# A change to a kernel

A Trainium2 kernel in raw Bass. Each change is traced through the code before it is run; then its result is given, and at the end why.

## The inputs

From the reference program:

~~~python
D_MODEL = 1024
BATCH = 1
SEQ = 512
DEPTH = 1
D_MIX = D_MODEL
EPS = 1e-6
GLA_HEADS = 4
GLA_DK = D_MODEL // 32
GLA_DV = D_MODEL // 16
GLA_QK = GLA_HEADS * GLA_DK
GLA_W = GLA_HEADS * GLA_DV
GLA_RANK = 16
GLA_TAU = 16.0
GLA_CHUNK = 64
FNET_GROUPS = 4
FNET_DG = D_MODEL // 16
FNET_W = FNET_GROUPS * FNET_DG
MLA_HEADS = 8
MLA_NOPE = D_MODEL // 16
MLA_ROPE = D_MODEL // 32
MLA_V = D_MODEL // 16
MLA_Q_RANK = D_MODEL // 4
MLA_KV_RANK = D_MODEL // 8
MLA_W = MLA_HEADS * MLA_V
ROPE_THETA = 10000.0
Q_BLOCK = 128
IN_SPLITS = (GLA_QK, GLA_QK, GLA_W, GLA_W, GLA_RANK, GLA_RANK, FNET_W, MLA_Q_RANK, MLA_KV_RANK, MLA_ROPE)
IN_WIDTH = GLA_QK * 2 + GLA_W * 2 + GLA_RANK * 2 + FNET_W + MLA_Q_RANK + MLA_KV_RANK + MLA_ROPE
N_GROUPS = 4
EXPERTS_PER_GROUP = 8
N_EXPERTS = N_GROUPS * EXPERTS_PER_GROUP
TOP_K = 2
D_EXPERT = D_MODEL // 4
kernel_name = "hybrid_gla_fnet_mla_hmoe_encoder"
~~~

The reference program's inputs, by name, type and shape:

~~~text
x: float32 [1, 512, 1024]
positions: int32 [1, 512]
norm1_g: float32 [1, 1024]
w_in: float32 [1, 1024, 1472]
gla_wa_f: float32 [1, 16, 128]
gla_ba_f: float32 [1, 128]
gla_wa_b: float32 [1, 16, 128]
gla_ba_b: float32 [1, 128]
gla_norm_g: float32 [1, 64]
fnet_w: float32 [1, 4, 64, 64]
mla_q_norm_g: float32 [1, 256]
mla_w_uq: float32 [1, 256, 768]
mla_kv_norm_g: float32 [1, 128]
mla_w_ukv: float32 [1, 128, 1024]
w_out: float32 [1, 1024, 1024]
norm2_g: float32 [1, 1024]
moe_w_rg: float32 [1, 1024, 4]
moe_b_rg: float32 [1, 4]
moe_w_re: float32 [1, 1024, 32]
moe_b_re: float32 [1, 32]
moe_w_gate: float32 [1, 32, 1024, 256]
moe_w_up: float32 [1, 32, 1024, 256]
moe_w_down: float32 [1, 32, 256, 1024]
final_norm_g: float32 [1024]
~~~

## The kernel

This version passes the check below. Parts that the changes do not touch are left out, as marked.

~~~python
from contextlib import ExitStack
import numpy as np
import concourse.bass as bass
from concourse import mybir
F32 = mybir.dt.float32
I32 = mybir.dt.int32
ALU = mybir.AluOpType
ACT = mybir.ActivationFunctionType
AX = mybir.AxisListType.X
P = 128
D = 1024
S = 512
T = S // P
C = D // P
EPS = 1e-6
GQ, GK, GV, GG, GA, FU, CQ, CKV, KR, W_IN = 0, 128, 256, 512, 768, 800, 1056, 1312, 1440, 1472
GH, GDK, GDV, TAU, CHUNK = 4, 32, 64, 16.0, 64
NCH = S // CHUNK
FREQ = S // 2 + 1
MH, NOPE, ROPE, MV = 8, 64, 32, 64
QD = NOPE + ROPE
HALF = ROPE // 2
NG, EPG, NE, DE = 4, 8, 32, 256
BLOCK = 64
RING = 4
FIRST = RING + 3
PAIRS = NE // 2
OVB = S // BLOCK
STACK, ONE_UP, SMALL = 65, 65 + NG + NE, 65 + NG + NE + BLOCK
EMPTY = 4096.0
NBIG = -1.0e30
MAGIC = 12582912.0
TWO_PI_PARTS = (6.28125, 0.0019350051879882812, 3.019916e-07, -1.9551e-11)
def psum_plan():
    plan, fills, frees = {}, [0] * 8, [0] * 8
    def use(key, bank, readers=1, fill=1):
        fills[bank] += fill
        before = frees[bank]
        frees[bank] += readers
        plan[key] = (bank, fills[bank], before, frees[bank])
    turn = [0]
    def ring(key, readers=1):
        use(key, turn[0] % 8, readers)
        turn[0] += 1
# ... lines 45 to 96 left out
    def late(key):
        use(key, 2 + turn[0] % 6)
        turn[0] += 1
    for step in OUT_ORDER:
# ... lines 101 to 103 left out
        elif step[0] not in ("pick", "norm"):
# ... lines 105 to 110 left out
OUT_ORDER = [("out", 0, 0), ("out", 0, 1), ("out", 1, 0), ("T", 0), ("norm", 0), ("out", 1, 1), ("Lf", 0),
# ... lines 112 to 114 left out
def attention_order():
    steps = []
    for i in range(T * MH + 5):
        if i < T * MH:
            steps.append(("S", i))
        if i == 2:
            steps += [("mT", c) for c in range(4)]
        if i >= 6 and i % 2 == 0:
            steps.append(("AV", (i - 6) // 2))
        if 0 <= i - 3 < T * MH:
            steps.append(("PT", i - 3))
    return steps
def shape_constants():
# ... lines 128 to 139 left out
    tri = np.stack([j < i, np.ones((P, P), bool)], axis=1)
# ... lines 141 to 151 left out
    rank = np.tile(np.arange(NE) - 100.0, (P, 1))
    return {"c_rank": rank.astype(f), "c_ident": np.eye(P, dtype=f), "c_dft": dft.astype(f), "c_chan": chan.astype(f),
            "c_mask": mask.astype(np.int32), "c_tri": tri.astype(f), "c_small": small.astype(f)}
def encoder_kernel(nc, d, out):
    ctx = ExitStack()
    with ctx:
        def sb(name, shape, dt=F32):
            return ctx.enter_context(nc.sbuf_tensor(name, shape, dt))
        def sem(name):
            return ctx.enter_context(nc.semaphore(name))
        PLAN, FILLS, FREES = psum_plan()
# ... lines 163 to 169 left out
        x2_d = nc.dram_tensor("x_scratch", (S, D), F32, kind="Internal").ap()
        list_d = nc.dram_tensor("list_scratch", (NE * S, 2), F32, kind="Internal").ap()
        y_d = nc.dram_tensor("y_scratch", (2 * S, D), F32, kind="Internal").ap()
        y_rows = y_d.rearrange("t (h n) -> (t h) n", h=2)
        X = sb("X", [P, T, D])
        MIX = sb("MIX", [P, T, D])
        XT = sb("XT", [P, C * S])
        WO = sb("WO", [P, C * D])
        EW = sb("EW", [P, RING, 3, C * DE])
        G = sb("G", [P, 5632])
        ident = sb("ident", [P, P])
        mask = sb("mask", [P, 2, P], I32)
        tri = sb("tri", [P, 2, P])
# ... lines 183 to 195 left out
        wts = sb("wts", [P, T, 2])
# ... lines 197 to 203 left out
        nmax = sb("nmax", [P, 1], I32)
        def view(region, start, shape):
            n = 1
            for s in shape:
                n *= s
            ap = region[:, start:start + n]
            if len(shape) == 1:
                return ap
            names = "abcd"[:len(shape)]
            return ap.rearrange(f"p ({' '.join(names)}) -> p {' '.join(names)}",
                                **{k: s for k, s in zip(names[1:], shape[1:])})
# ... lines 215 to 220 left out
        AB = view(WO, 4096, (2, 2, S))
# ... lines 222 to 231 left out
        V = view(ew01, 8192, (T, MH * MV))
# ... lines 233 to 278 left out
        Y = view(G, 2560, (2, 512))
# ... lines 280 to 290 left out
        rt = view(G, 160, (T, 14, NE))
        mska = view(G, 2048, (T, NE))
        oh = view(G, 2176, (T, 2, NE))
        lst = G[0:NE, 2048:2304]
        lv = view(G, 4352, (3, NE))
        ovl = view(G, 4448, (8,))
        ov_g = sb("ov_g", [P, 1], I32)
# ... lines 298 to 301 left out
        banks = [ctx.enter_context(nc.psum_tensor(f"bank{b}", [P, 512], F32)) for b in range(8)]
# ... lines 303 to 348 left out
        held_done = sem("held_done")
        SQ2, SQ3 = T + 2 * T + GH, 3 * T + 2 * T + GH
        neg_max = sem("neg_max")
        wr_scaled = sem("wr_scaled")
        x2_stored = sem("x2_stored")
        logit_ready = sem("logit_ready")
        rexp_ready = sem("rexp_ready")
        picks_ready = sem("picks_ready")
        dest_ready = sem("dest_ready")
        list_filled = sem("list_filled")
        fill_ready = sem("fill_ready")
        scattered = sem("scattered")
        list_loaded = sem("list_loaded")
        idx_ready = sem("idx_ready")
        nmax_ready = sem("nmax_ready")
        xg_landed = [sem(f"xg_landed{s}") for s in range(2)]
        sel_ready = sem("sel_ready")
        sel4_ready = sem("sel4_ready")
        row_ready = sem("row_ready")
        early_idx = sem("early_idx")
        xg_scaled = sem("xg_scaled")
        pick_done = sem("pick_done")
        picked = sem("picked")
        gu_landed = [sem(f"gu_landed{s}") for s in range(FIRST)]
        dn_landed = [sem(f"dn_landed{s}") for s in range(FIRST)]
        xe_full = sem("xe_full")
        xe_ready = sem("xe_ready")
        gu_full = sem("gu_full")
        silu_done = sem("silu_done")
        hg_ready = sem("hg_ready")
        hT_full = sem("hT_full")
# ... lines 380 to 404 left out
        def open_bank(key):
            b, _, before, _ = PLAN[key]
            if before:
                nc.tensor.wait_ge(bank_free[b], before)
            return banks[b]
        def close_bank(ins, key):
            ins.then_inc(bank_full[PLAN[key][0]], 1)
        def filled(eng, key):
            b, full, _, _ = PLAN[key]
            eng.wait_ge(bank_full[b], full)
            return banks[b]
        def free_bank(ins, key):
            ins.then_inc(bank_free[PLAN[key][0]], 1)
        def drained(eng, key):
            b, _, _, after = PLAN[key]
            eng.wait_ge(bank_free[b], after)
        def linker(eng, chain):
            count = [0]
            def link(ins):
                count[0] += 1
                ins.then_inc(chain, 1)
                eng.wait_ge(chain, count[0])
            return link
        N_CONSTS = 13
        block = ctx.enter_context(nc.Block())
        @block.sync
        def _(sp):
            sp.dma_start(small[:, :], d["c_small"]).then_inc(first_landed, 16)
            sp.dma_start(posi[:, :],
                         d["positions"].rearrange("b (t p) -> p (b t)", p=P),
                         allow_slow_non_contiguous=True).then_inc(first_landed, 16)
            sp.dma_start(ident[:, :], d["c_ident"]).then_inc(first_landed, 16)
            sp.dma_start(gain1[:, :], d["norm1_g"][0].rearrange("(p c) -> p c", c=C)).then_inc(first_landed, 16)
            for t in range(T):
# ... lines 439 to 446 left out
            for dst, src in ((ba[:, 0:1], d["gla_ba_f"].rearrange("l n -> n l")),
# ... lines 448 to 452 left out
                             (mask[:, :, :], d["c_mask"]),
                             (tri[:, :, :], d["c_tri"]),
                             (rank[:, :], d["c_rank"]),
                             (wr[:, :, 0:NG], d["moe_w_rg"][0].rearrange("(p c) n -> p c n", c=C)),
# ... lines 457 to 481 left out
            def load_gate_up(place, e):
                one = isinstance(e, int)
                for w, src in enumerate((w_gate_v, w_up_v)):
                    sp.dma_start(gu_at[place][:, w * C * DE:(w + 1) * C * DE],
                                 src[e] if one else src[e].rearrange("e p n -> p (e n)")).then_inc(gu_landed[place], 16)
            def load_down(place, e):
                one = isinstance(e, int)
                sp.dma_start(dn_at[place].rearrange("p (c n) -> p c n", c=2),
                             w_down_v[e] if one else w_down_v[e].rearrange("e p c n -> p (e c) n")).then_inc(dn_landed[place], 16)
# ... lines 491 to 504 left out
                if t == T - 1:
                    for u in range(T):
                        for n in range(2):
                            drained(sp, ("out", u, n))
                    load_gate_up(RING + 1, RING + 1)
                    load_down(RING, RING)
                for n in range(2):
                    drained(sp, ("out", t, n))
                sp.dma_start(x2_d[t * P:(t + 1) * P, :], X[:, t, :]).then_inc(x2_stored, 16)
            for t in range(T):
                drained(sp, ("Lf", t))
            load_gate_up(RING + 2, RING + 2)
            sp.wait_ge(pick_done, 1)
            sp.wait_ge(x2_stored, 16 * T)
            load_down(RING + 2, RING + 2)
            sp.wait_ge(nmax_ready, 1)
            load_down(RING + 1, RING + 1)
            sp.wait_ge(gu_full, 1)
            load_gate_up(0, FIRST)
            sp.wait_ge(gu_full, 2)
            load_gate_up(1, FIRST + 1)
            sp.wait_ge(y_full, 1)
            load_down(0, FIRST)
            for e in range(FIRST + 2, NE):
                sp.wait_ge(gu_full, e - FIRST + 1)
                load_gate_up(e % FIRST, e)
                sp.wait_ge(y_full, e - FIRST)
                load_down((e - 1) % FIRST, e - 1)
            sp.wait_ge(y_full, NE - FIRST)
            load_down((NE - 1) % FIRST, NE - 1)
            sp.wait_ge(xe_full, NE)
# ... lines 536 to 538 left out
            sp.dma_start(gfb, d["final_norm_g"].partition_broadcast(P)).then_inc(gf_landed, 16)
            sp.wait_ge(nmax_ready, 1)
            sp.wait_ge(y_full, NE)
            with sp.If(sp.value_load(nmax[0:1, 0:1]) > BLOCK):
                with sp.Fori(0, NE) as e:
                    with sp.Fori(0, OVB) as k:
# ... lines 545 to 557 left out
            for t in range(T):
                sp.wait_ge(out_ready, t + 1)
                sp.dma_start(out_v[:, t, :], X[:, t, :]).then_inc(out_stored, 16)
            sp.wait_ge(out_stored, 16 * T)
        @block.tensor
        def _(pe):
            pe.wait_ge(first_landed, 64)
            for t in range(T):
                pe.wait_ge(x_landed[t], 16)
                for c in range(C):
                    if t == 0:
                        open_bank(("xT", c))
                    mm = pe.transpose(banks[PLAN[("xT", c)][0]][:, t * P:(t + 1) * P], X[:, t, c:D:C], ident[:, :])
                    if t == T - 1:
                        close_bank(mm, ("xT", c))
            def by_feature(key, col, width):
                ps = open_bank(key)
                for c in range(C):
                    mm = pe.matmul(ps[0:width, :], w_in_sb[:, c, col:col + width], xnT[:, c, :],
                                   start=(c == 0), stop=(c == C - 1))
                close_bank(mm, key)
            def by_token(key, t, col, width):
                ps = open_bank(key)
                for c in range(C):
                    mm = pe.matmul(ps[:, 0:width], xnT[:, c, t * P:(t + 1) * P], w_in_sb[:, c, col:col + width],
                                   start=(c == 0), stop=(c == C - 1))
                close_bank(mm, key)
            pe.wait_ge(win_landed[1], 16)
            ps = open_bank(("pT", 1))
            for c in range(C):
                drained(pe, ("xT", c))
# ... lines 589 to 592 left out
            ps = open_bank("R")
            close_bank(pe.matmul(ps[:, :], ones, rdiag, start=True, stop=True), "R")
            by_feature(("pT", 2), GK, 128)
            pe.wait_ge(win_landed[0], 16)
# ... lines 597 to 601 left out
            for t in range(T):
                by_token(("ckr", t), t, CKV, 160)
                by_token(("ucq", t), t, FU, 512)
                if t == 0:
                    pe.wait_ge(gate_w_landed, 16 * 8)
                    drained(pe, ("pT", 0))
                    for dd in range(2):
                        ps = open_bank(("z", dd))
                        close_bank(pe.matmul(ps[:, :], wa[:, dd, :], gaT[:, :], start=True, stop=True), ("z", dd))
            pe.wait_ge(win_landed[2], 16)
            for t in range(T):
# ... lines 613 to 615 left out
            for t in range(T):
                mm = pe.transpose(ps[:, t * P:(t + 1) * P], ckr[:, t, 0:128], ident[:, :])
            close_bank(mm, "ckvT")
            for c in range(2):
                ps = open_bank(("cqT", c))
                for t in range(T):
                    mm = pe.transpose(ps[:, t * P:(t + 1) * P], ucq[:, t, 256 + c:512:2], ident[:, :])
                close_bank(mm, ("cqT", c))
            drained(pe, "ckvT")
            pe.wait_ge(mla_w_landed, 32)
            for h in range(0, MH, 2):
                ps = open_bank(("kT", h))
                for u in range(2):
                    mm = pe.matmul(ps[NOPE * u:NOPE * (u + 1), :], w_ukv[:, h + u, 0:NOPE], ckvT, start=True, stop=True)
                close_bank(mm, ("kT", h))
            for t in range(T):
                ps = open_bank(("V", t))
                close_bank(pe.matmul(ps[:, :], ckvT[:, t * P:(t + 1) * P], w_ukv[:, :, NOPE:],
                                     start=True, stop=True), ("V", t))
            pe.wait_ge(kr_rot, 1)
            ps = open_bank("krT")
            for t in range(T):
                mm = pe.transpose(ps[0:QD, t * P:(t + 1) * P], krp[:, t, :], ident[:, :])
            close_bank(mm, "krT")
            drained(pe, ("cqT", 0))
# ... lines 641 to 657 left out
            for i in range(2):
                for blk in range(2):
                    at = (2 * i + blk) * P
                    mm = pe.matmul(ps[:, at:at + P], chan[:, i, :], fw[:, blk, :], start=True, stop=True)
            close_bank(mm, "M")
            for i in range(4):
# ... lines 664 to 673 left out
            for dd in range(2):
                ps = open_bank(("kendT", dd))
                for t in range(T):
                    mm = pe.transpose(ps[:, t * P:(t + 1) * P], gexp[:, dd, 0, t * P:(t + 1) * P], ident[:, :])
                close_bank(mm, ("kendT", dd))
            for dd in range(2):
                drained(pe, ("kendT", dd))
                for odd in range(2):
                    ps = open_bank(("kv", dd, odd))
                    rows = slice(CHUNK * odd, CHUNK * odd + CHUNK)
                    for t in range(T):
                        for h in range(GH):
                            mm = pe.matmul(ps[GDK * h:GDK * (h + 1), t * GDV:(t + 1) * GDV],
                                           kend_tok[rows, dd, t, GDK * h:GDK * (h + 1)],
                                           vg[rows, t, GDV * h:GDV * (h + 1)], start=True, stop=True)
                    close_bank(mm, ("kv", dd, odd))
            pe.wait_ge(q_diag_ready, 2 * GH)
            for t in range(T):
                for dd in range(2):
                    ps = open_bank(("att", t, dd))
                    close_bank(pe.matmul(ps[:, :], kinv[:, dd, t * P:(t + 1) * P],
                                         q_diag[:, dd, t].rearrange("p h n -> p (h n)"), start=True, stop=True),
                               ("att", t, dd))
            pe.wait_ge(q_rot, T)
            for h in range(MH):
                ps = open_bank(("qT", h))
                for t in range(T):
                    mm = pe.transpose(ps[0:QD, t * P:(t + 1) * P], qs[:, t, h, :], ident[:, :])
                close_bank(mm, ("qT", h))
            pe.wait_ge(state_diag_ready, 2 * GH)
            for t in range(T):
# ... lines 705 to 707 left out
                for h in range(GH):
                    pe.matmul(ps[:, h * GDV:(h + 1) * GDV], att[:, t, h, :], vg[:, t, GDV * h:GDV * (h + 1)],
                              start=(h == 0), stop=False, skip_group_check=True)
                for dd in range(2):
                    for u in range(2):
                        n = 2 * t + u
                        if n != (0 if dd == 0 else NCH - 1):
                            mm = pe.matmul(ps[CHUNK * u:CHUNK * (u + 1), 0:GH * GDV],
                                           qdec[:, dd, n * CHUNK:(n + 1) * CHUNK],
                                           state_diag[:, dd, n].rearrange("p h v -> p (h v)"),
                                           start=False, stop=False, skip_group_check=True)
                close_bank(mm, ("o", t))
            pe.wait_ge(krope_copied, 16 * (MH - 1))
# ... lines 721 to 726 left out
            for kind, i in attention_order():
                if kind == "S":
                    ps = open_bank(("S", i))
                    tq, h = i // MH, i % MH
                    close_bank(pe.matmul(ps[:, :], qT[0:QD, h, tq * P:(tq + 1) * P], kT[0:QD, h, :],
                                         start=True, stop=True), ("S", i))
                elif kind == "mT":
                    if i == 0:
# ... lines 735 to 738 left out
                    for t in range(T):
                        mm = pe.transpose(ps[:, t * P:(t + 1) * P], MIX[:, t, i * P:(i + 1) * P], ident[:, :])
                    close_bank(mm, ("mT", i))
                elif kind == "PT":
                    pe.wait_ge(norm_ready, i + 1)
                    ps = open_bank(("PT", i))
                    for kc in range(T):
                        mm = pe.transpose(ps[:, kc * P:(kc + 1) * P], probs[:, i % 4, kc * P:(kc + 1) * P], ident[:, :])
                    close_bank(mm, ("PT", i))
                else:
# ... lines 749 to 767 left out
            for step in OUT_ORDER:
# ... lines 769 to 776 left out
                elif kind == "T":
                    drained(pe, ("out", t, 0))
                    drained(pe, ("out", t, 1))
                    for q in range(2):
                        ps = open_bank(("x2T", t, q))
                        for j in range(4):
                            c = 4 * q + j
                            mm = pe.transpose(ps[:, j * P:(j + 1) * P], X[:, t, c:D:C], ident[:, :])
                        close_bank(mm, ("x2T", t, q))
                elif kind == "Lf":
                    drained(pe, ("x2T", t, 0))
                    drained(pe, ("x2T", t, 1))
                    ps = open_bank(step)
                    for c in range(C):
                        half = slice(64 * (c % 2), 64 * (c % 2) + 64)
                        mm = pe.matmul(ps[half, 0:P], wr[:, c, :], xnT[:, c, t * P:(t + 1) * P],
                                       start=(c < 2), stop=(c >= C - 2))
                    close_bank(mm, step)
                elif kind == "L":
                    drained(pe, ("Lf", t))
                    ps = open_bank(step)
                    close_bank(pe.matmul(ps[:, 0:NG + NE], lf[t % 2], small[:, STACK:ONE_UP], start=True, stop=True), step)
                elif kind == "pick":
                    pe.wait_ge(sel_ready, 2 * t + 2)
                    drained(pe, ("out", t, 0))
                    drained(pe, ("out", t, 1))
                    if t == 0:
                        for i in range(T * MH - 3, T * MH):
                            drained(pe, ("S", i))
                    for n in range(2):
                        mm = pe.matmul(banks[n][:, :], sel0[:, t].rearrange("p e s -> p (e s)"),
                                       X[:, t, n * 512:(n + 1) * 512], start=(t == 0), stop=(t == T - 1))
                    if t == T - 1:
                        mm.then_inc(pick_done, 1)
                elif kind == "pos":
                    pe.wait_ge(picks_ready, t + 1)
                    ps = open_bank(step)
                    for u in range(t + 1):
                        mm = pe.matmul(ps[:, 0:NE], tri[:, 1 if u < t else 0, :], mska[:, u, :],
                                       start=(u == 0), stop=(u == t))
                    close_bank(mm, step)
            def tokens(pair, half):
                for j in range(4):
                    mm = pe.transpose(banks[half][:, j * P:(j + 1) * P], xg[pair % 2][:, 4 * half + j:D:C], ident[:, :])
                return mm
            pe.wait_ge(sel4_ready, T)
            for pair in (1, 2):
                ps = open_bank(("ids", pair))
                for t in range(T):
                    mm = pe.matmul(ps[:, 0:2], sel4[:, t, 2 * pair - 2:2 * pair].rearrange("p e s -> p (e s)"),
                                   lrow[:, t, 0, :], start=(t == 0), stop=(t == T - 1))
                close_bank(mm, ("ids", pair))
                if pair == 1:
                    pe.wait_ge(picked, 2)
                    for half in range(2):
                        tokens(0, half).then_inc(xe_full, 1)
            ps = open_bank("count")
            for u in range(T):
                mm = pe.matmul(ps[:, 0:NE], tri[:, 1, :], mska[:, u, :], start=(u == 0), stop=(u == T - 1))
            close_bank(mm, "count")
            def gate_up(place, par, buf):
                bank = banks[2 + par]
                wv = gu_at[place].rearrange("p (w c n) -> p w c n", w=2, c=C)
                for c in range(C):
                    for m in range(2):
                        mm = pe.matmul(bank[BLOCK * m:BLOCK * (m + 1), 0:2 * P].rearrange("p (w n) -> p w n", w=2),
                                       xeT[:, buf, c, par * BLOCK:(par + 1) * BLOCK],
                                       wv[:, :, c, m * P:(m + 1) * P], start=(c == 0), stop=(c == C - 1))
                return mm
            def transpose_h(par):
                return pe.transpose(banks[6 + par][:, 0:P], hg[:, par], ident[:, :])
            def down(place, par):
                bank = banks[4 + par]
                wv = dn_at[place].rearrange("p (c n) -> p c n", c=2)
                for m in range(2):
                    for q in range(2):
                        mm = pe.matmul(bank[BLOCK * q:BLOCK * (q + 1), :], hT[:, par, m, :],
                                       wv[:, m, q * 512:(q + 1) * 512], start=(m == 0), stop=(m == 1))
                return mm
            def next_tokens(pair, half):
                pe.wait_ge(xg_scaled, pair)
                pe.wait_ge(xe_ready, 2 * pair - 1 + half)
                tokens(pair, half).then_inc(xe_full, 1)
            def expert(e):
                par, (place, loads) = e % 2, place_of(e)
                pe.wait_ge(gu_landed[place], loads * 32)
                pe.wait_ge(xe_ready, e + 2 - par)
                if e >= 2:
                    pe.wait_ge(hg_ready, e - 1)
                gate_up(place, par, e // 2 % 2).then_inc(gu_full, 1)
                if e == 1:
                    pe.wait_ge(list_loaded, 32)
                    ps = open_bank("listT")
                    pe.transpose(ps[:, 0:NE], lst[:, 0::2], ident[0:NE, 0:NE])
                    close_bank(pe.transpose(ps[:, NE:2 * NE], lst[:, 1::2], ident[0:NE, 0:NE]), "listT")
                    drained(pe, "count")
                    last_down(0)
                    for half in range(2):
                        next_tokens(1, half)
                if 2 <= e < NE - 2:
                    next_tokens(e // 2 + 1, par)
                if e >= 2:
                    last_down(e - 1)
                pe.wait_ge(hg_ready, e + 1)
                if e < 2:
                    drained(pe, ("ids", e + 1))
                else:
                    pe.wait_ge(hT_ready, e - 1)
                if e == 1:
                    drained(pe, "listT")
                transpose_h(par).then_inc(hT_full, 1)
            def last_down(e):
                place, loads = place_of(e)
                pe.wait_ge(dn_landed[place], loads * 16)
                pe.wait_ge(hT_ready, e + 1)
                if e >= 2:
                    pe.wait_ge(y_ready, e - 1)
                down(place, e % 2).then_inc(y_full, 1)
            def place_of(e):
                return e % FIRST, e // FIRST + 1
            for t in range(T):
                drained(pe, ("pos", t))
# ... lines 899 to 901 left out
            last_down(NE - 1)
            pe.wait_ge(nmax_ready, 1)
            pe.wait_ge(y_ready, NE)
            with pe.If(pe.value_load(nmax[0:1, 0:1]) > BLOCK):
                pe.nop().then_inc(ov_y, 1)
                with pe.Fori(0, NE * OVB) as n:
                    pe.wait_ge(ov_sc, n + 1)
                    for c in range(C):
                        mm = pe.transpose(banks[c // 4][:, c % 4 * P:(c % 4 + 1) * P], ovx[:, c:D:C], ident[:, :])
                    mm.then_inc(ov_xt, 1)
                    pe.wait_ge(ov_w, n * 48 + 48)
# ... lines 913 to 919 left out
        def _(act):
            link = linker(act, act_chain)
            norms = [0]
            def root_guess(dst, src):
                norms[0] += 1
                act.wait_ge(var_ready, norms[0])
                link(act.activation(dst, src, ACT.Ln))
                act.activation(dst, dst, ACT.Exp, scale=-0.5).then_inc(guess_ready, 1)
            act.preload_act_table_set("natural_log_exp_and_others")
            def square_x(t):
                act.wait_ge(x_landed[t], 16)
                act.activation(junk, X[:, t, :], ACT.Square, accum_out=stat[:, t:t + 1]).then_inc(squares_ready, 1)
                act.wait_ge(squares_ready, t + 1)
# ... lines 933 to 945 left out
            def copy_ckr(t):
                ps = filled(act, ("ckr", t))
                free_bank(act.activation(ckr[:, t, :], ps[:, 0:160], ACT.Copy, scale=stat[:, 8 + t:9 + t]), ("ckr", t))
                drained(act, ("ckr", t))
                act.activation(squares_out[:, 0:128], ckr[:, t, 0:128], ACT.Square, accum_out=stat[:, 20 + t:21 + t]).then_inc(squares_ready, 1)
                act.wait_ge(squares_ready, T + 2 * t + 1)
                drained(act, ("ucq", t))
                act.activation(squares_out, ucq[:, t, 256:512], ACT.Square, accum_out=stat[:, 16 + t:17 + t]).then_inc(squares_ready, 1)
                act.wait_ge(squares_ready, T + 2 * t + 2)
# ... lines 955 to 1075 left out
            for c in range(4, C):
                ins = act.activation(xeT[:, 0, c], banks[1][:, (c - 4) * P:(c - 3) * P], ACT.Copy, scale=gain2[:, c:c + 1])
            ins.then_inc(xe_ready, 1)
            def expert(e):
                act.wait_ge(gu_full, e + 1)
                if e >= 2:
                    act.wait_ge(hg_ready, e - 1)
                act.activation(hs[:, e % 2], banks[2 + e % 2][:, 0:P], ACT.Silu).then_inc(silu_done, 1)
            def copy_tokens(pair, half):
                act.wait_ge(xe_full, 2 * pair + half + 1)
                act.activation(xeT[:, pair % 2, 4 * half:4 * half + 4],
                               banks[half][:, :].rearrange("p (j s) -> p j s", j=4), ACT.Copy).then_inc(xe_ready, 1)
            for e in range(NE):
                expert(e)
                if e == 0:
                    act.wait_ge(scattered, 16 * 2 * T)
                    for i in range(2):
                        act.dma_start(lst[:, i * P:(i + 1) * P],
                                      list_d.rearrange("(e s) o -> e (s o)", e=NE)[:, 0:2 * BLOCK]).then_inc(list_loaded, 16)
                if e == 1:
                    copy_tokens(1, 0)
                    copy_tokens(1, 1)
                if 2 <= e < NE - 2:
                    copy_tokens(e // 2 + 1, e % 2)
            act.wait_ge(nmax_ready, 1)
            act.wait_ge(y_ready, NE)
            with act.If(act.value_load(nmax[0:1, 0:1]) > BLOCK):
                with act.Fori(0, NE * OVB) as n:
                    act.wait_ge(ov_xt, n + 1)
                    for half in range(2):
                        act.activation(xeT[:, 0, 4 * half:4 * half + 4],
# ... lines 1107 to 1116 left out
        def _(dve):
            link = linker(dve, dve_chain)
            norms = [0]
            def variance(dst, ss, n):
                dve.tensor_scalar(dst, ss, 1.0 / n, EPS, ALU.mult, ALU.add).then_inc(var_ready, 1)
                norms[0] += 1
            def refine(guess, var, tmp, count=None):
                dve.wait_ge(guess_ready, count or norms[0])
                link(dve.tensor_tensor(tmp, guess, guess, ALU.mult))
                link(dve.scalar_tensor_tensor(tmp, tmp, -0.5, var, ALU.mult, ALU.mult))
                link(dve.scalar_tensor_tensor(guess, tmp, 1.5, guess, ALU.add, ALU.mult))
# ... lines 1128 to 1136 left out
            for part in TWO_PI_PARTS:
                link(dve.scalar_tensor_tensor(ang, kk, -part, ang, ALU.mult, ALU.add))
            link(dve.tensor_scalar(ang, ang, 3.1415925, -3.1415925, ALU.min, ALU.max))
            link(dve.scalar_tensor_tensor(kk, ang, -1.0, ang, ALU.mult, ALU.min))
            dve.tensor_scalar(kk, kk, float(np.pi / 2), None, ALU.add).then_inc(angles_ready, 1)
# ... lines 1142 to 1148 left out
            for t in range(T):
                dve.tensor_scalar(rdiag[:, t * P:(t + 1) * P], ident[:, :], stat[:, 8 + t:9 + t], None,
                                  ALU.mult).then_inc(rstd_ready, 1)
            ps = filled(dve, "R")
# ... lines 1153 to 1160 left out
            def copy_ucq(t):
                ps = filled(dve, ("ucq", t))
                free_bank(dve.tensor_scalar(ucq[:, t, :], ps[:, :], stat[:, 8 + t:9 + t], None, ALU.mult), ("ucq", t))
# ... lines 1164 to 1260 left out
            for t in range(T):
                dve.wait_ge(squares_ready, T + 8 + t + 1)
                link(dve.tensor_reduce(rgla[:, 3, t * GH:(t + 1) * GH], osq[:, t].rearrange("p (h v) -> p h v", h=GH),
                                       AX, ALU.add))
            variance(rgla[:, 0], rgla[:, 3], GDV)
            dve.wait_ge(var_ready, norms[0])
# ... lines 1267 to 1273 left out
            def normalise(i):
                drained(dve, ("S", i))
                link(dve.reciprocal(ri[:, i:i + 1], rs[:, i:i + 1]))
                dve.tensor_scalar(probs[:, i % 4], probs[:, i % 4], ri[:, i:i + 1], None, ALU.mult).then_inc(norm_ready, 1)
            for i in range(T * MH + 6):
                if i < T * MH:
                    ps = filled(dve, ("S", i))
                    dve.tensor_reduce(nm[:, i:i + 1], ps[:, :], AX, ALU.max, negate=True).then_inc(neg_max, 1)
                if 1 <= i <= T * MH:
                    normalise(i - 1)
# ... lines 1284 to 1290 left out
                    dve.wait_ge(av_done, (tq + 1) * 4)
                    free_bank(dve.tensor_copy(xnT[:, 4:8, tq * P:(tq + 1) * P],
                                              ps[:, :].rearrange("p (c n) -> p c n", c=4)), ("O", tq))
            def first_max(vals, k, t, r, onehot, m):
                link(dve.tensor_reduce(m, vals, AX, ALU.max))
                a = rt[:, t, r, 0:k]
                b = rt[:, t, 0, 12:13]
                link(dve.scalar_tensor_tensor(a, vals, m, rank[:, 0:k], ALU.is_equal, ALU.mult))
                link(dve.tensor_reduce(b, a, AX, ALU.min))
                return dve.tensor_scalar(onehot, a, b, None, ALU.is_equal)
            def weights(t):
                sc = rt[:, t, 0]
                dve.wait_ge(rexp_ready, 2 * t + 2)
                link(dve.tensor_scalar(sc[:, 8:9], sc[:, 4:5], 1.0, sc[:, 0:1], ALU.add, ALU.mult))
                link(dve.reciprocal(wts[:, t, 0:1], sc[:, 8:9]))
                link(dve.tensor_tensor(wts[:, t, 1:2], wts[:, t, 0:1], sc[:, 4:5], ALU.mult))
            for step in OUT_ORDER:
                kind, t = step[0:2]
                if kind == "out":
                    n = step[2]
                    ps = filled(dve, step)
                    xs = X[:, t, n * 512:(n + 1) * 512]
                    free_bank(dve.tensor_tensor(xs, ps[:, :], xs, ALU.add), step)
                elif kind == "norm":
                    drained(dve, ("out", t, 0))
                    drained(dve, ("out", t, 1))
                    dve.wait_ge(squares_ready, SQ2 + 2 * t + 2)
                    dve.tensor_scalar(rn2[:, t, 1:2], rn2[:, t, 0:1], rn2[:, t, 4:5], EPS, ALU.add, ALU.add).then_inc(var_ready, 1)
                    norms[0] += 1
                    dve.wait_ge(var_ready, norms[0])
                    refine(rn2[:, t, 2:3], rn2[:, t, 1:2], rn2[:, t, 3:4])
# ... lines 1322 to 1327 left out
                elif kind == "L":
                    ps = filled(dve, step)
                    free_bank(dve.scalar_tensor_tensor(lg[:, t, :], ps[:, 0:NG + NE], rn2[:, t, 2:3], rbias[:, :], ALU.mult, ALU.add), step)
                    drained(dve, step)
                    sc = rt[:, t, 0]
                    ohg, l32 = rt[:, t, 2, 0:NG], rt[:, t, 4]
                    dve.tensor_reduce(sc[:, 3:4], lg[:, t, 0:NG], AX, ALU.max, negate=True).then_inc(logit_ready, 1)
                    link(first_max(lg[:, t, 0:NG], NG, t, 3, ohg, sc[:, 2:3]))
                    link(dve.tensor_scalar(ohg, ohg, -NBIG, NBIG, ALU.mult, ALU.add))
                    link(dve.tensor_tensor(l32.rearrange("p (g e) -> p g e", g=NG),
                                           lg[:, t, NG:].rearrange("p (g e) -> p g e", g=NG),
                                           ohg.unsqueeze(2).to_broadcast([P, NG, EPG]), ALU.add))
                    link(first_max(l32, NE, t, 8, oh[:, t, 0], sc[:, 6:7]))
                    link(dve.scalar_tensor_tensor(l32, oh[:, t, 0], 4 * NBIG, l32, ALU.mult, ALU.add))
                    link(first_max(l32, NE, t, 9, oh[:, t, 1], sc[:, 7:8]))
                    dve.tensor_tensor(mska[:, t], oh[:, t, 0], oh[:, t, 1], ALU.add).then_inc(picks_ready, 1)
                    dve.tensor_tensor(sc[:, 5:6], sc[:, 7:8], sc[:, 6:7], ALU.subtract).then_inc(logit_ready, 1)
                elif kind == "pos":
                    ps = filled(dve, step)
                    link(dve.scalar_tensor_tensor(pos1[:, t], ps[:, 0:NE], 1.0, mska[:, t], ALU.add, ALU.mult))
                    for e in range(2):
                        dve.tensor_scalar(sel0[:, t, e], small[:, ONE_UP:], pos1[:, t, e:e + 1], rn2[:, t, 2:3],
                                          ALU.is_equal, ALU.mult).then_inc(sel_ready, 1)
                    dve.tensor_tensor(sel4[:, t], pos1[:, t, 2:6].unsqueeze(2).to_broadcast([P, 4, BLOCK]),
                                      small[:, ONE_UP:].unsqueeze(1).to_broadcast([P, 4, BLOCK]),
                                      ALU.is_equal).then_inc(sel4_ready, 1)
                    row, rows2 = rt[:, t, 10], rt[:, t, 11:13]
                    free_bank(dve.tensor_tensor(row, ps[:, 0:NE], small[:, 0:NE], ALU.add), step)
                    drained(dve, step)
                    link(dve.tensor_tensor(rows2, oh[:, t], row.unsqueeze(1).to_broadcast([P, 2, NE]), ALU.mult))
                    link(dve.tensor_reduce(rt[:, t, 0, 10:12], rows2, AX, ALU.add))
                    dve.tensor_copy(dest[:, t, :], rt[:, t, 0, 10:12]).then_inc(dest_ready, 1)
                    if t < T - 1:
                        weights(t)
            dve.wait_ge(pick_done, 1)
            dve.wait_ge(x2_stored, 16 * T)
            dve.tensor_copy(xg[0][:, 0:512], banks[0][:, :]).then_inc(picked, 1)
            for pair in (1, 2):
                ps = filled(dve, ("ids", pair))
                link(dve.tensor_scalar(rgla[:, 0, pair:pair + 1], ps[:, 0:1], 0.0, EMPTY, ALU.is_equal, ALU.mult))
                dve.scalar_tensor_tensor(gidx[:, pair:pair + 1], ps[:, 0:1], -1.0, rgla[:, 0, pair:pair + 1],
                                         ALU.add, ALU.add).then_inc(early_idx, 1)
                free_bank(dve.tensor_copy(rslot[:, pair:pair + 1], ps[:, 1:2]), ("ids", pair))
                if pair == 1:
                    dve.wait_ge(xe_full, 1)
                    dve.tensor_tensor(xeT[:, 0, 0:4], banks[0][:, :].rearrange("p (j s) -> p j s", j=4),
                                      gain2[:, 0:4].unsqueeze(2).to_broadcast([P, 4, P]), ALU.mult).then_inc(xe_ready, 1)
            weights(T - 1)
            ps = filled(dve, "count")
            free_bank(dve.tensor_reduce(lv[:, 0, 0:1], ps[:, 0:NE], AX, ALU.max), "count")
            drained(dve, "count")
            dve.tensor_copy(nmax[:, :], lv[:, 0, 0:1]).then_inc(nmax_ready, 1)
            def gated(e):
                dve.wait_ge(silu_done, e + 1)
                if e >= 2:
                    dve.wait_ge(hT_full, e - 1)
                dve.tensor_tensor(hg[:, e % 2], hs[:, e % 2], banks[2 + e % 2][:, P:2 * P], ALU.mult).then_inc(hg_ready, 1)
            def copy_h(e):
                dve.wait_ge(hT_full, e + 1)
                if e >= 2:
                    dve.wait_ge(y_full, e - 1)
                dve.tensor_copy(hT[:, e % 2].rearrange("p m s -> p (m s)"), banks[6 + e % 2][:, 0:P]).then_inc(hT_ready, 1)
            def copy_y(e):
                dve.wait_ge(y_full, e + 1)
                if e >= 2:
                    dve.wait_ge(y_stored[e % 2], e // 2 * 16)
                dve.tensor_copy(Y[:, e % 2], banks[4 + e % 2][:, :]).then_inc(y_ready, 1)
            def scale_tokens(pair):
                if pair == 1:
                    dve.wait_ge(g2_landed, 16)
                if pair < 3:
                    drained(dve, ("ids", pair))
                dve.wait_ge(xg_landed[pair % 2], (pair + 1) // 2 * 16)
                dve.scalar_tensor_tensor(xg[pair % 2], xg[pair % 2], rslot[:, pair:pair + 1], g2b[:, :],
                                         ALU.mult, ALU.mult).then_inc(xg_scaled, 1)
            def read_list():
                ps = filled(dve, "listT")
                link(dve.tensor_copy(lv[:, 2], ps[:, 0:NE]))
                dve.tensor_scalar(sidx[:, :], lv[:, 2], 2.0, small[:, 40:41], ALU.mult, ALU.add).then_inc(idx_ready, 1)
                link(dve.tensor_scalar(lv[:, 0], lv[:, 2], float(S + 1), -float(S), ALU.is_ge, ALU.mult))
                for q in range(2):
                    rows = slice(q * BLOCK, (q + 1) * BLOCK)
                    dve.scalar_tensor_tensor(gidx[rows, 3:PAIRS], lv[rows, 2, 6 + q:NE:2], -1.0, lv[rows, 0, 6 + q:NE:2],
                                             ALU.add, ALU.add).then_inc(idx_ready, 1)
                link(dve.tensor_copy(rslot[0:BLOCK, 3:PAIRS], ps[0:BLOCK, NE + 6:2 * NE:2]))
                free_bank(dve.tensor_copy(rslot[BLOCK:P, 3:PAIRS], ps[BLOCK:P, NE + 7:2 * NE:2]), "listT")
                drained(dve, "listT")
            for e in range(NE):
                if e == 1:
                    read_list()
                gated(e)
                if e >= 1:
                    copy_y(e - 1)
                copy_h(e)
                if e == 0:
                    scale_tokens(1)
                elif e % 2 == 1 and (e + 3) // 2 < PAIRS:
                    scale_tokens((e + 3) // 2)
            copy_y(NE - 1)
            dve.wait_ge(nmax_ready, 1)
            with dve.If(dve.value_load(nmax[0:1, 0:1]) > BLOCK):
                with dve.Fori(0, NE * OVB) as n:
                    dve.wait_ge(ov_list, n * 32 + 32)
                    dve.tensor_scalar(ovl[:, 2:3], ovl[:, 0:1], float(S + 1), -float(S), ALU.is_ge, ALU.mult).then_inc(ov_tmp, 1)
                    dve.tensor_scalar(ov_s[:, :], ovl[:, 0:1], 2.0, small[:, 40:41], ALU.mult, ALU.add).then_inc(ov_idx, 1)
# ... lines 1433 to 1442 left out
            def mean_square(t):
                dve.wait_ge(squares_ready, SQ3 + t + 1)
                variance(stat[:, 52 + t:53 + t], stat[:, 48 + t:49 + t], D)
                dve.wait_ge(var_ready, norms[0])
            def root(t):
                dve.wait_ge(guess_ready, norms[0])
                guess, tmp = stat[:, 56 + t:57 + t], stat[:, 60 + t:61 + t]
                link(dve.tensor_tensor(tmp, guess, guess, ALU.mult))
                link(dve.scalar_tensor_tensor(tmp, tmp, -0.5, stat[:, 52 + t:53 + t], ALU.mult, ALU.mult))
                dve.scalar_tensor_tensor(guess, tmp, 1.5, guess, ALU.add, ALU.mult).then_inc(root_ready, 1)
            def finish(t):
                dve.wait_ge(root_ready, t + 1)
                dve.scalar_tensor_tensor(X[:, t, :], X[:, t, :], stat[:, 56 + t:57 + t], gfb,
                                         ALU.mult, ALU.mult).then_inc(out_ready, 1)
            dve.wait_ge(gf_landed, 16)
            for t in range(T):
                dve.wait_ge(x_back[t], 16)
                dve.wait_ge(pair_landed[t][0], 16)
                link(dve.scalar_tensor_tensor(X[:, t, :], ypair[:, t, 0], wts[:, t, 0:1], X[:, t, :], ALU.mult, ALU.add))
                if t >= 1:
                    mean_square(t - 1)
                dve.wait_ge(pair_landed[t][1], 16)
                dve.scalar_tensor_tensor(X[:, t, :], ypair[:, t, 1], wts[:, t, 1:2], X[:, t, :],
                                         ALU.mult, ALU.add).then_inc(x3_ready, 1)
                if t >= 1:
# ... lines 1468 to 1473 left out
        def _(pool):
            link = linker(pool, pool_chain)
            def hold():
                pool.tensor_tensor(held[:, 0:1], held[:, 1:2], held[:, 1:2], ALU.add).then_inc(held_done, 1)
# ... lines 1478 to 1490 left out
            def rotate(x1, x2, o1, o2, sin, cos, t1, t2, t3, t4):
                link(pool.tensor_tensor(t1, x1, cos, ALU.mult))
                link(pool.tensor_tensor(t2, x2, sin, ALU.mult))
                link(pool.tensor_tensor(t3, x1, sin, ALU.mult))
                link(pool.tensor_tensor(t4, x2, cos, ALU.mult))
                link(pool.tensor_tensor(o1, t1, t2, ALU.subtract))
                return pool.tensor_tensor(o2, t3, t4, ALU.add)
            pool.wait_ge(consts_landed, 16 * N_CONSTS)
            pool.tensor_tensor(wr[:, :, :], wr[:, :, :], gain2[:, :].unsqueeze(2).to_broadcast([P, C, 64]),
# ... lines 1500 to 1535 left out
            def scatter(e):
                pool.wait_ge(y_ready, e + 1)
                pool.indirect_dma_start(y_rows, bass.IndirectOffsetOnAxis(ap=sidx[:, e:e + 1], axis=0),
                                        Y[:, e % 2], None,
                                        bounds_check=4 * S - 1, oob_is_err=False).then_inc(y_stored[e % 2], 16)
            def gather(pair):
                pool.wait_ge(*((pick_done, 1) if pair == 1 else (xe_full, 2 * pair - 2)))
                pool.indirect_dma_start(xg[pair % 2], None, x2_d,
                                        bass.IndirectOffsetOnAxis(ap=gidx[:, pair:pair + 1], axis=0),
                                        bounds_check=S - 1, oob_is_err=False).then_inc(xg_landed[pair % 2], 16)
# ... lines 1546 to 1554 left out
            for q in range(2):
                pool.wait_ge(y_stored[q], 16 * NE // 2)
            pool.wait_ge(nmax_ready, 1)
            with pool.If(pool.value_load(nmax[0:1, 0:1]) > BLOCK):
                with pool.Fori(0, NE * OVB) as n:
# ... lines 1560 to 1576 left out
_INS = ["x", "positions", "norm1_g", "w_in", "gla_wa_f", "gla_ba_f", "gla_wa_b", "gla_ba_b", "gla_norm_g", "fnet_w",
        "mla_q_norm_g", "mla_w_uq", "mla_kv_norm_g", "mla_w_ukv", "w_out", "norm2_g", "moe_w_rg", "moe_b_rg",
        "moe_w_re", "moe_b_re", "moe_w_gate", "moe_w_up", "moe_w_down", "final_norm_g"]
def kernel(**inputs):
# ... lines 1581 to 1588 left out
    for name, a in given.items():
        arrays[f"in_{name}"] = a
        aps[name] = nc.dram_tensor(f"in_{name}", a.shape, _mybir.dt.from_np(a.dtype), kind="ExternalInput").ap()
    out = nc.dram_tensor("out_0", (1, S, D), F32, kind="ExternalOutput").ap()
# ... lines 1593 to 1595 left out
~~~

## The check

Each version is built for the chip and then run in the instruction-level simulator with its race detector on. The run must end, and the outputs must be finite and agree with the reference within bounds. A version can fail by a data race, a semaphore race, a deadlock, NaN or inf, wrong values, a read of memory that it has not written, or a refusal by the build. The simulator fills memory that was never written with NaN and refuses most reads of bytes that still belong to an earlier tile.

## Change 1, to the kernel above

~~~diff
--- before.py
+++ after.py
@@ -361,6 +361,7 @@
         list_loaded = sem("list_loaded")
         idx_ready = sem("idx_ready")
         nmax_ready = sem("nmax_ready")
+        weights_ready = sem("weights_ready")
         xg_landed = [sem(f"xg_landed{s}") for s in range(2)]
         sel_ready = sem("sel_ready")
         sel4_ready = sem("sel4_ready")
@@ -517,7 +518,7 @@
             sp.wait_ge(pick_done, 1)
             sp.wait_ge(x2_stored, 16 * T)
             load_down(RING + 2, RING + 2)
-            sp.wait_ge(nmax_ready, 1)
+            sp.wait_ge(weights_ready, 1)
             load_down(RING + 1, RING + 1)
             sp.wait_ge(gu_full, 1)
             load_gate_up(0, FIRST)
@@ -570,6 +571,8 @@
                     mm = pe.transpose(banks[PLAN[("xT", c)][0]][:, t * P:(t + 1) * P], X[:, t, c:D:C], ident[:, :])
                     if t == T - 1:
                         close_bank(mm, ("xT", c))
+            def keep_busy(ps):
+                pe.matmul(ps[:, :], ident[:, :], X[:, 0, 0:512], start=True, stop=True)
             def by_feature(key, col, width):
                 ps = open_bank(key)
                 for c in range(C):
@@ -797,6 +800,8 @@
                     ps = open_bank(step)
                     close_bank(pe.matmul(ps[:, 0:NG + NE], lf[t % 2], small[:, STACK:ONE_UP], start=True, stop=True), step)
                 elif kind == "pick":
+                    if t == T - 1:
+                        keep_busy(open_bank(("ids", 1)))
                     pe.wait_ge(sel_ready, 2 * t + 2)
                     drained(pe, ("out", t, 0))
                     drained(pe, ("out", t, 1))
@@ -809,8 +814,10 @@
                     if t == T - 1:
                         mm.then_inc(pick_done, 1)
                 elif kind == "pos":
+                    ps = open_bank(step)
+                    if t == T - 1:
+                        keep_busy(ps)
                     pe.wait_ge(picks_ready, t + 1)
-                    ps = open_bank(step)
                     for u in range(t + 1):
                         mm = pe.matmul(ps[:, 0:NE], tri[:, 1 if u < t else 0, :], mska[:, u, :],
                                        start=(u == 0), stop=(u == t))
@@ -830,10 +837,11 @@
                     pe.wait_ge(picked, 2)
                     for half in range(2):
                         tokens(0, half).then_inc(xe_full, 1)
-            ps = open_bank("count")
-            for u in range(T):
-                mm = pe.matmul(ps[:, 0:NE], tri[:, 1, :], mska[:, u, :], start=(u == 0), stop=(u == T - 1))
-            close_bank(mm, "count")
+            def counts():
+                ps = open_bank("count")
+                for u in range(T):
+                    mm = pe.matmul(ps[:, 0:NE], tri[:, 1, :], mska[:, u, :], start=(u == 0), stop=(u == T - 1))
+                close_bank(mm, "count")
             def gate_up(place, par, buf):
                 bank = banks[2 + par]
                 wv = gu_at[place].rearrange("p (w c n) -> p w c n", w=2, c=C)
@@ -864,6 +872,8 @@
                 if e >= 2:
                     pe.wait_ge(hg_ready, e - 1)
                 gate_up(place, par, e // 2 % 2).then_inc(gu_full, 1)
+                if e == 0:
+                    counts()
                 if e == 1:
                     pe.wait_ge(list_loaded, 32)
                     ps = open_bank("listT")
@@ -1303,7 +1313,7 @@
                 dve.wait_ge(rexp_ready, 2 * t + 2)
                 link(dve.tensor_scalar(sc[:, 8:9], sc[:, 4:5], 1.0, sc[:, 0:1], ALU.add, ALU.mult))
                 link(dve.reciprocal(wts[:, t, 0:1], sc[:, 8:9]))
-                link(dve.tensor_tensor(wts[:, t, 1:2], wts[:, t, 0:1], sc[:, 4:5], ALU.mult))
+                return dve.tensor_tensor(wts[:, t, 1:2], wts[:, t, 0:1], sc[:, 4:5], ALU.mult)
             for step in OUT_ORDER:
                 kind, t = step[0:2]
                 if kind == "out":
@@ -1358,7 +1368,7 @@
                     link(dve.tensor_reduce(rt[:, t, 0, 10:12], rows2, AX, ALU.add))
                     dve.tensor_copy(dest[:, t, :], rt[:, t, 0, 10:12]).then_inc(dest_ready, 1)
                     if t < T - 1:
-                        weights(t)
+                        link(weights(t))
             dve.wait_ge(pick_done, 1)
             dve.wait_ge(x2_stored, 16 * T)
             dve.tensor_copy(xg[0][:, 0:512], banks[0][:, :]).then_inc(picked, 1)
@@ -1372,11 +1382,12 @@
                     dve.wait_ge(xe_full, 1)
                     dve.tensor_tensor(xeT[:, 0, 0:4], banks[0][:, :].rearrange("p (j s) -> p j s", j=4),
                                       gain2[:, 0:4].unsqueeze(2).to_broadcast([P, 4, P]), ALU.mult).then_inc(xe_ready, 1)
-            weights(T - 1)
-            ps = filled(dve, "count")
-            free_bank(dve.tensor_reduce(lv[:, 0, 0:1], ps[:, 0:NE], AX, ALU.max), "count")
-            drained(dve, "count")
-            dve.tensor_copy(nmax[:, :], lv[:, 0, 0:1]).then_inc(nmax_ready, 1)
+            weights(T - 1).then_inc(weights_ready, 1)
+            def most():
+                ps = filled(dve, "count")
+                free_bank(dve.tensor_reduce(lv[:, 0, 0:1], ps[:, 0:NE], AX, ALU.max), "count")
+                drained(dve, "count")
+                dve.tensor_copy(nmax[:, :], lv[:, 0, 0:1]).then_inc(nmax_ready, 1)
             def gated(e):
                 dve.wait_ge(silu_done, e + 1)
                 if e >= 2:
@@ -1414,6 +1425,7 @@
                 drained(dve, "listT")
             for e in range(NE):
                 if e == 1:
+                    most()
                     read_list()
                 gated(e)
                 if e >= 1:
~~~

### Trace

**Step 1. The hunks in order.**
- New semaphore `weights_ready`.
- SP: the wait before `load_down(RING + 1, RING + 1)` moves from `nmax_ready` to `weights_ready`.
- PE: new `keep_busy(ps)`, a 128x512 matmul of `ident` and `X[:, 0, 0:512]` into a bank.
- PE `pick`, t=3: `keep_busy(open_bank(("ids", 1)))` goes before the waits.
- PE `pos`: `open_bank` moves above the `picks_ready` wait, and t=3 gets a `keep_busy`.
- PE: the count matmuls (reading `tri` and `mska`) become `counts()`, called in `expert(0)` after `gate_up(...).then_inc(gu_full, 1)`.
- DVE: `weights` returns its last instruction. Trips 0 to 2 link it, and trip 3 increments `weights_ready`.
- DVE: the count reduction and `nmax` copy become `most()`, called at e=1 before `read_list()`.

**Step 2. `weights_ready`.** It has one increment, from the last `tensor_tensor` of `weights(3)`, and one wait, `sp.wait_ge(weights_ready, 1)`. No second source can meet that wait. `weights` reads `rt` columns `sc[...]`. `rt = view(G, 160, (T, 14, NE))` covers G columns 160 to 160+4*14*32 = 1952. The definition of `dn_at` is left out, so which bytes `load_down(5, 5)` overwrites cannot be read. If they are the `rt` columns, the final reader there is the instruction carrying the increment, with its predecessors linked. If they reach `mska` or `lv`, the weaker wait would not cover those. That stays open and carries no weight.

**Step 3. Is `wts[:, 3, 1:2]` still safe without its link?** Its printed reader is the final combine on DVE. Before that, SP passes `weights_ready` and issues `load_down(5, 5)`. PE waits on `dn_landed[5]` in `last_down(5)` and increments `y_full`, which DVE waits for in `copy_y(5)`. This chain orders the write before the read. `wts[:, 3, 0:1]` remains linked. Any reader in the omitted Pool lines is not visible.

**Step 4. `keep_busy` operands.** The stationary operand is `ident` [128,128] and the moving one is `X[:, 0, 0:512]` [128,512], both F32 in SBUF. The output is 512 fp32 columns, which is exactly one 2 KiB bank. PE waited `drained(pe, ("out", 0, 0))` in the `("T", 0)` step, so DVE's addition into that half is complete. The later reads by `pick` show X[:, 0] has to remain live there.

**Step 5. Does `keep_busy` pollute results?** In `pos`, t=3, it fills the bank, then u=0 issues `start=(u == 0)` over columns 0:32. As the Trainium skill's PSUM page states, `first_mm` clears the written bits of the bank and overwrites. DVE reads only `ps[:, 0:NE]`. For ids 1 the later matmuls start fresh on columns 0:2, and the readers take columns 0 and 1. Both writers are full-row PE instructions completing in program order. No stale sum survives.

**Step 6. Can opening early deadlock?** `open_bank` in `pos` waits on frees of earlier uses, which the old code also awaited directly after `picks_ready`. The `("ids", 1)` threshold is the same at both openings. `pick` 3 needs `sel_ready` 8, so `pos` 3 already precedes it on PE. The full `OUT_ORDER` and bank plan are left out, so whether a later step shares that bank is unseen. No printed line shows a cycle.

**Step 7. DVE and PE at experts 0 and 1.** PE e=0: `gate_up(0)`, `counts()`, then `hg_ready >= 1`. DVE e=0: `gated(0)`, `copy_h(0)`, `scale_tokens(1)`. None needs the count. DVE e=1: `most()` needs the count bank full, already issued in PE's e=0 trip. PE e=1 waits `list_loaded >= 32`, opens `listT`, and `drained(pe, "count")` is satisfied by `most()`. `read_list` follows. SP's later wait for `nmax_ready` comes after expert loads that no longer depend on it. No cycle appears. The count bank number is left out; `drained(pe, "count")` sits before `last_down(0)`, which writes bank 4.

**Step 8. `lv` reuse.** `most()` writes `lv[:, 0, 0:1]`, waits `drained(dve, "count")`, and copies it to `nmax`. `read_list` first links `tensor_copy(lv[:, 2], ...)`, whose chain wait comes after that copy in DVE's strict FIFO, and only afterwards rewrites `lv[:, 0]`. This closes.

**Step 9. What else did the old place of the counts protect?** The moved read is `mska[:, u, :]` for u = 0..3. `mska = view(G, 2048, (T, NE))` is G columns 2048 to 2176, with all 128 partitions as contraction rows. A second name covers the same bytes: `lst = G[0:NE, 2048:2304]`, partitions 0 to 31, columns 2048 to 2304. So `lst` covers all of `mska` on 32 partitions.

The writer of `lst` is ACT after `expert(0)`: `act.wait_ge(scattered, 16 * 2 * T)` (128), then `act.dma_start(lst[:, i * P:(i + 1) * P], ...)` for i=0,1. The i=0 transfer writes columns 2048 to 2176, exactly `mska`.

**Step 10. Which waits stand before that DMA?** ACT's `expert(0)` waits `gu_full >= 1`; the `hg_ready` wait applies only for e >= 2. Before the change, PE issued the four count matmuls before `gate_up(0)`. Matmuls complete in program order, so `gu_full = 1` meant `mska` had been read.

Now PE's order is `gate_up(0, ...).then_inc(gu_full, 1)`, then `counts()`. The value 1 says nothing about the count matmuls. `close_bank(mm, "count")` increments a `bank_full` that only DVE's `most()` waits for, at e=1. ACT's printed path from `gu_full` to the DMA has no wait for that.

**Step 11. Can `scattered` supply the order?** It counts 2*T scatters into `list_d`, whose printed prerequisites are destinations (`dest_ready`), fills and weights from the routing phase. The issuing Pool lines are left out. The printed consumers of the count result are DVE's `most()` and then the `nmax` readers: SP, PE, ACT, DVE and Pool near their ends. DVE now makes `nmax_ready` only at e=1, and PE's e=1 waits on `list_loaded`. Nothing shown makes the scatters follow `counts()`, and their data does not need it.

Thus PE reading `mska[0:32]` and the DMA writing `lst` are unordered. Should the DMA land first, the counts would also sum list entries. With usual timing the short matmuls probably finish first, so the values may be right, but the ordering is missing.

**Step 12. Weighing.** The earliest supported fault is a write-after-read race in SBUF: the `lst` DMA against the `mska` read in `counts()`, on G columns 2048 to 2176, partitions 0 to 31. It rests on printed aliases and printed ACT and PE orders. The `keep_busy` writes, semaphore counts and `nmax` relocation close as far as printed. The `dn_at` and bank-plan questions remain secondary. The forecast is that the race detector reports a data race.

Verdict before the run: it fails with a data race (chance of passing: 13 in 100).

### Result

The version failed with a data race.

~~~text
RaceCondition: Single-core race (core 0)
WRITE(G) without proper synchronization with prior op READ(G) which is PE instruction #866, but this WRITE is only synchronized with PE instructions through #865. The current op is SDMA packets on HWDGE queue of Activation (qActDynamicHW) engines 0,1,2,3,4,5,6,7,8,9,10,11,12,13,14,15 (#0 on engine 0).
Prior Instruction I-1622 :  PE Matmult wait:S[bank_free5]>=27 out=[dt.float32@bank5_set:[[512, 128], [1, 32]]] in=[dt.float32@G_set+2048:[[5632, 128], [1, 32]], dt.float32@tri_set+128:[[256, 128], [1, 128]]] start_tensor_calc=True stop_tensor_calc=False tile_size=(128, 128) tile_position=(0, 0) 
Current Instruction I-3281 : ACT DMACopy wait:S[scattered]>=128 out=[dt.float32@G_set+2048:[[5632, 32], [1, 128]]] in=[dt.float32@list_scratch_set:[[1024, 32], [1, 128]]] queue=qActDynamicHW mode=Copy oob_is_err=True cce_op=AluOpType.bypass single_packet=False ant_dge_precooked=True  update:S[list_loaded]+=16
~~~

## Trying a fix

Steps 9 and 10 found this. PE #866 is the first matmul of `counts()`, reading `mska` at G+2048; the ACT copy into `lst` waits only for `scattered` >= 128 and is ordered through #865. ACT must also wait for `bank_full` of "count", incremented by the last count matmul.

~~~diff
--- before.py
+++ after.py
@@ -1099,4 +1099,5 @@
                 expert(e)
                 if e == 0:
+                    filled(act, "count")
                     act.wait_ge(scattered, 16 * 2 * T)
                     for i in range(2):
~~~

PE matmuls complete in order, so the count bank's fill covers all four reads of `mska` before either `lst` copy is issued. PE reaches `counts()` without waiting for ACT's later work, and ACT's `expert(0)` precedes the new wait, so no printed cycle appears. Later fills of that bank also come from PE in order. The remaining risk is a hidden alias behind `weights_ready`, in the bytes of the unprinted `dn_at[5]`. Chance of passing: 85 in 100.

The patched version passed the check.

The run confirms that the wait closes the reported race and that no fault the check can see lay behind it; the patched version was not run on a chip. The try's argument against a cycle also rests on the left-out bank plan, which fixes the frees that `counts()` waits for. The patch cures the fault: the DMAs now follow the last count matmul. It keeps `counts()` behind `gate_up`. Calling `counts()` ahead of `gate_up` in `expert(0)` would also mend it, but takes back that part of the change.

## Why change 1 failed

The deciding rule comes from the message and the code: a write must be synchronised with the earlier read. Before the change the count matmuls stood ahead of `gate_up` on PE, so ACT's wait in `expert(0)` covered their reads as well. A chip is exposed too, since the Trainium skill's architecture overview calls unsynchronised access to the same memory a real hazard. An early DMA would corrupt the counts and so `nmax`. The race was not run on a chip.

The trace in hindsight. The forecast was right, and by the real cause. Steps 9 and 10 decided it.

Step 4 argues loosely from "The later reads by `pick`": `pick` reads `X[:, 0]` only at t=0, and `start=(t == 0)`, `stop=(t == T - 1)` put that trip before the `keep_busy` of `pick` 3.

Step 11 calls the scatters' prerequisites "printed", but the issuing lines are left out, so "weights" was a guess. The message settles that `scattered` does not supply the order, and that the count bank is bank5, open in step 7. Steps 2 and 6 rested on left-out lines; the doubts there about `dn_at` and the bank plan are settled only by the patched version passing in the simulator.

To carry over. When a read moves behind an instruction that carries a semaphore increment, list every waiter on that increment and check whether it, or work ordered behind it, overwrites the read bytes, under any name that aliases them, with no other wait that orders the write after the read.
